# A change to a kernel

A Trainium2 kernel in raw Bass. Each change is traced through the code before it is run; then its result is given, and at the end why.

## The inputs

From the reference program:

~~~python
D_MODEL = 1024
BATCH = 1
SEQ = 512
DEPTH = 1
LRU_HEADS = 8
LRU_BLOCK = D_MODEL // 8
D_LRU = LRU_HEADS * LRU_BLOCK
CONV_GROUPS = 4
D_CONV = CONV_GROUPS * (D_MODEL // 8)
D_MIX = D_LRU + D_CONV
D_IN = 2 * D_LRU + 3 * D_CONV
IN_SPLITS = (D_LRU, 2 * D_LRU, 2 * D_LRU + D_CONV, 2 * D_LRU + 2 * D_CONV)
LRU_CONV_W = 4
LRU_PADS = ((LRU_CONV_W - 1, 0), (0, LRU_CONV_W - 1))
LRU_C = 8.0
SHORT_CONV_W = 3
PEER_HEADS = 8
PEER_QDIM = 256
PEER_HALF = PEER_QDIM // 2
N_KEYS = 128
N_EXPERTS = N_KEYS * N_KEYS
PEER_TOPK = 16
PEER_CHUNK = 128
LN_EPS = 1e-5
RMS_EPS = 1e-6
ALPHA = (2.0 * DEPTH) ** 0.25
BETA = (8.0 * DEPTH) ** -0.25
kernel_name = "hymba_griffin_shortconv_peer_encoder_block"
_drawn_inputs = setup_inputs
def setup_inputs(seed: int = 0) -> dict:
    key = jax.random.key(seed)
    ks = jax.random.split(key, 28)
    f32 = jnp.float32
    L = DEPTH
    def nrm(k, shape, scale):
        return jax.random.normal(k, shape, f32) * scale
    a0 = jax.random.uniform(ks[10], (L, 2, D_LRU), f32, minval=0.9, maxval=0.999)
    p = a0 ** (1.0 / LRU_C)
    lam = jnp.log(p) - jnp.log1p(-p)
    return {
        "x": nrm(ks[0], (BATCH, SEQ, D_MODEL), 1.0),
        "ln_emb_g": 1.0 + nrm(ks[1], (D_MODEL,), 0.02),
        "ln_emb_b": nrm(ks[2], (D_MODEL,), 0.02),
        "w_in": nrm(ks[3], (L, D_MODEL, D_IN), D_MODEL ** -0.5),
        "lru_conv_w": nrm(ks[4], (L, 2, LRU_CONV_W, D_LRU), LRU_CONV_W ** -0.5),
        "lru_conv_b": nrm(ks[5], (L, 2, D_LRU), 0.01),
        "lru_wa": nrm(ks[6], (L, 2, LRU_HEADS, LRU_BLOCK, LRU_BLOCK), LRU_BLOCK ** -0.5),
        "lru_ba": nrm(ks[7], (L, 2, D_LRU), 0.01),
        "lru_wx": nrm(ks[8], (L, 2, LRU_HEADS, LRU_BLOCK, LRU_BLOCK), LRU_BLOCK ** -0.5),
        "lru_bx": nrm(ks[9], (L, 2, D_LRU), 0.01),
        "lru_lambda": lam,
        "conv_w": nrm(ks[11], (L, SHORT_CONV_W, D_CONV), SHORT_CONV_W ** -0.5),
        "norm_lru_g": 1.0 + nrm(ks[12], (L, D_LRU), 0.02),
        "norm_conv_g": 1.0 + nrm(ks[13], (L, D_CONV), 0.02),
        "w_out": nrm(ks[14], (L, D_MIX, D_MODEL), BETA * D_MIX ** -0.5),
        "ln1_g": 1.0 + nrm(ks[15], (L, D_MODEL), 0.02),
        "ln1_b": nrm(ks[16], (L, D_MODEL), 0.02),
        "peer_wq": nrm(ks[17], (L, D_MODEL, PEER_HEADS * PEER_QDIM), D_MODEL ** -0.5),
        "peer_k1": nrm(ks[18], (L, N_KEYS, PEER_HALF), PEER_HALF ** -0.5),
        "peer_k2": nrm(ks[19], (L, N_KEYS, PEER_HALF), PEER_HALF ** -0.5),
        "peer_u": nrm(ks[20], (L, N_EXPERTS, D_MODEL), D_MODEL ** -0.5),
        "peer_v": nrm(ks[21], (L, N_EXPERTS, D_MODEL), BETA),
        "ln2_g": 1.0 + nrm(ks[22], (L, D_MODEL), 0.02),
        "ln2_b": nrm(ks[23], (L, D_MODEL), 0.02),
    }
def setup_inputs(seed=0):
    import zlib
    import numpy as np
    out = dict(_drawn_inputs(seed))
    spreads = {}
    factors = {'lru_ba': 20.279, 'lru_bx': 6.741, 'norm_conv_g': 2.694, 'ln2_g': 7.967, 'ln2_b': 8.217}
    for name, (base, spread) in spreads.items():
        noise = np.random.default_rng([zlib.crc32(name.encode()), seed]).standard_normal(out[name].shape)
        drawn = base * np.exp(spread * noise) if base else spread * noise
        out[name] = __import__('jax').numpy.asarray(drawn.astype(out[name].dtype))
    for name, factor in factors.items():
        out[name] = (out[name] * factor).astype(out[name].dtype)
    return out
~~~

## The kernel

This version passes the check below. Parts that the changes do not touch are left out, as marked.

~~~python
from contextlib import ExitStack
import numpy as np
import concourse.bass as bass
from concourse import mybir
F32 = mybir.dt.float32
F32R = mybir.dt.float32r
BF16 = mybir.dt.bfloat16
U32 = mybir.dt.uint32
ALU = mybir.AluOpType
ACT = mybir.ActivationFunctionType
AX = mybir.AxisListType
P = 128
T, D = 512, 1024
TB, KD = T // P, D // P
HALF_D = D // 2
HEADS = 8
CONV = 4
MIX = HEADS + CONV
D_IN = 2 * D + 3 * CONV * P
LRU_W, SHORT_W = 4, 3
PAD = LRU_W - 1
LRU_C = 8.0
QH, TOPK = 8, 16
KEYS = 128
SLOTS = QH * TOPK
LN_EPS, RMS_EPS = 1e-5, 1e-6
ALPHA = 2.0 ** 0.25
NEG = -3.0e38
DT = TB
DTOK = DT * P
LAG = [-1, 0, 1, 2]
QC = 2 * QH
EXTRA = 2
PER_TB = EXTRA + 16
MADE = QC + DT * PER_TB
PC_CONVW, PC_CONVB, PC_BA, PC_BX, PC_LAM = 0, 64, 80, 96, 112
PC_SHORT, PC_GLRU, PC_GCONV = 0, 12, 20
COL_X, COL_GATE, COL_CB, COL_CC, COL_CX = 0, HEADS, 2 * HEADS, 2 * HEADS + CONV, 2 * HEADS + 2 * CONV
class Chain:
    def __init__(self, eng, sem):
        self.eng, self.sem, self.n = eng, sem, 0
    def __call__(self, ins):
# ... lines 43 to 45 left out
def after(eng, sem, count):
    if not isinstance(count, int) or count > 0:
        eng.wait_ge(sem, count)
def build(nc, a, out, gates_dram, act_dram):
    ctx = ExitStack()
    with ctx:
        sem = lambda name: ctx.enter_context(nc.semaphore(name))
        sb = lambda name, shape, dt=F32: ctx.enter_context(nc.sbuf_tensor(name, shape, dt))
        bank = [ctx.enter_context(nc.psum_tensor(f"bank{i}", [P, 512], F32)) for i in range(8)]
        h = sb("h", [P, TB, D])
        ident = sb("ident", [P, P])
        ones = sb("ones", [P, P])
        iota = sb("iota", [P, KEYS])
        small = sb("small", [P, 8])
        mixer(nc, a, sem, bank, h, ident, ones, iota, small)
        xhi = sb("xhi", [P, KD, T], F32R)
        xlo = sb("xlo", [P, KD, T], F32R)
        acts = ActPipeline(nc, a, sem, sb, bank, ident, xhi, xlo)
        with ExitStack() as rs:
            rb = lambda name, shape, dt=F32: rs.enter_context(nc.sbuf_tensor(name, shape, dt))
            top = rb("top", [P, TB, QH, TOPK])
            pos = rb("pos", [P, TB, QH, TOPK], U32)
            key = rb("key", [P, TB, QH, 2, TOPK], U32)
            queries(nc, a, sem, bank, h, ident, xhi, xlo, acts, act_dram, top, pos, key)
            gates(nc, sem, bank, ident, iota, acts, act_dram, top, pos, key, gates_dram)
        experts(nc, a, sem, bank, h, small, acts, act_dram, gates_dram, out)
def mixer(nc, a, sem, bank, h, ident, ones, iota, small):
    V, S, G = nc.vector, nc.scalar, nc.gpsimd
    with ExitStack() as st:
        sb = lambda name, shape, dt=F32: st.enter_context(nc.sbuf_tensor(name, shape, dt))
        hT = sb("hT", [P, KD, T])
        NW = 4
# ... lines 78 to 123 left out
        HX, HC = HEADS, 2 * HEADS
# ... lines 125 to 129 left out
            def _(sp_eng):
                eng = sp_eng
                for tb in range(TB):
                    eng.dma_start(h[:, tb, :], a["x"][0, tb * P:(tb + 1) * P, :]).then_inc(x_loaded[tb], 16)
                for n, c in enumerate(order):
                    if n >= NW:
                        eng.wait_ge(z_done, n - NW + 1)
                    eng.dma_start(wbuf[n % NW][:, :, :],
                                  a["w_in"][0, :, c * P:(c + 1) * P].rearrange("(k p) c -> p k c", p=P)
                                  ).then_inc(w_loaded[n % NW], 16)
                    if n == 12:
                        eng.dma_start(wo[:, :, :], a["w_out"][0].rearrange("(k p) n -> p k n", p=P)
                                      ).then_inc(wo_loaded, 16)
# ... lines 143 to 432 left out
class ActPipeline:
    UB = 4
    def __init__(self, nc, a, sem, sb, bank, ident, xhi, xlo):
        self.nc, self.bank, self.ident, self.xhi, self.xlo = nc, bank, ident, xhi, xlo
        self.rows = a["peer_u"][0]
        self.raw = [sb(f"u_raw{i}", [P, D]) for i in range(self.UB)]
        self.hi = [sb(f"ut_hi{i}", [P, KD, P], F32R) for i in range(2)]
        self.lo = [sb(f"ut_lo{i}", [P, KD, P], F32R) for i in range(2)]
        self.gel = sb("gel", [P, 2, DTOK])
        self.loaded = [sem(f"u_loaded{i}") for i in range(self.UB)]
# ... lines 443 to 455 left out
    def turn(self, eng, m, r, loads):
        raw = self.raw[r % self.UB]
        eng.wait_ge(self.loaded[r % self.UB], 16 * loads)
        for half in range(2):
            after(eng, self.lo_ready, 2 * m + half - 1)
            for k in range(4):
                j = 4 * half + k
                ins = self.nc.tensor.transpose(self.bank[half][:, k * P:(k + 1) * P], raw[:, j * P:(j + 1) * P],
                                               self.ident[:, :])
            ins.then_inc(self.turned, 1)
    def product(self, eng, m, r):
        eng.wait_ge(self.lo_ready, 2 * m + 2)
        after(eng, self.ready, m - 1)
        i = 0
        for k in range(KD):
            for u, x in ((self.hi, self.xhi), (self.hi, self.xlo), (self.lo, self.xhi)):
                ins = self.nc.tensor.matmul(self.bank[2 + r % 2][:, 0:DTOK], u[r % 2][:, k, :], x[:, k, 0:DTOK],
                                            start=(i == 0), stop=(i == 3 * KD - 1))
                i += 1
        ins.then_inc(self.done, 1)
    def upper(self, eng, m, r):
        after(eng, self.done, m - 1)
        for half in range(2):
            eng.wait_ge(self.turned, 2 * m + half + 1)
            self.nc.scalar.activation(self.hi[r % 2][:, 4 * half:4 * half + 4, :],
                                      self.bank[half].rearrange("p (k e) -> p k e", k=4),
                                      ACT.Copy).then_inc(self.hi_ready, 1)
    def gelu(self, eng, m, r):
        eng.wait_ge(self.done, m + 1)
        self.nc.scalar.activation(self.gel[:, r % 2, :], self.bank[2 + r % 2][:, 0:DTOK], ACT.Gelu).then_inc(self.ready, 1)
# ... lines 486 to 488 left out
    def lower(self, eng, m, r):
        for half in range(2):
            at = (slice(None), slice(4 * half, 4 * half + 4), slice(None))
            eng.wait_ge(self.hi_ready, 2 * m + half + 1)
            self.nc.vector.tensor_tensor(out=self.lo[r % 2][at], in0=self.bank[half].rearrange("p (k e) -> p k e", k=4),
                                         in1=self.hi[r % 2][at].bitcast(F32), op=ALU.subtract).then_inc(self.lo_ready, 1)
def queries(nc, a, sem, bank, h, ident, xhi, xlo, acts, act_dram, top, pos, key):
    V, S, G = nc.vector, nc.scalar, nc.gpsimd
    UB = acts.UB
    with ExitStack() as st:
        sb = lambda name, shape, dt=F32: st.enter_context(nc.sbuf_tensor(name, shape, dt))
        NW = 3
# ... lines 501 to 518 left out
            def _(eng):
                def load_wq(n):
                    after(eng, wq_lo_ready, n - NW + 1)
                    eng.dma_start(wq[n % NW][:, :, :],
                                  a["peer_wq"][0, :, n * P:(n + 1) * P].rearrange("(k p) c -> p k c", p=P)
                                  ).then_inc(wq_loaded[n % NW], 16)
                for n in range(NW):
                    load_wq(n)
                eng.dma_start(keys[:, 0, :], a["peer_k1"][0]).then_inc(keys_loaded, 16)
                eng.dma_start(keys[:, 1, :], a["peer_k2"][0]).then_inc(keys_loaded, 16)
                for m in range(UB):
                    acts.load(eng, m, m)
                for n in range(QC):
                    if n + NW < QC:
                        load_wq(n + NW)
                    acts.load_ahead(eng, n, n)
                    acts.store(eng, n, n, act_dram)
            @block.scalar
            def _(eng):
                def wq_upper(n):
                    eng.wait_ge(wq_loaded[n % NW], 16 * (n // NW + 1))
                    after(eng, q_done, n - 1)
                    S.activation(wq_hi[n % 2][:, :, :], wq[n % NW][:, :, :], ACT.Copy).then_inc(wq_hi_ready, 1)
                wq_upper(0)
                for i in range(2 * TB):
                    tb, half = i // 2, i % 2
                    eng.wait_ge(t_done, i + 1)
                    S.activation(xhi[:, 4 * half:4 * half + 4, tb * P:(tb + 1) * P],
                                 bank[half].rearrange("p (k t) -> p k t", k=4), ACT.Copy).then_inc(x_hi_ready, 1)
                wq_upper(1)
                eng.wait_ge(kt_done, 1)
                S.activation(keysT[:, :, :], bank[6][:, 0:2 * P].rearrange("p (s k) -> p s k", s=2),
                             ACT.Copy).then_inc(kt_ready, 1)
                acts.upper(eng, 0, 0)
                for n in range(QC):
                    eng.wait_ge(q_done, n + 1)
                    after(eng, s_done, n - 1)
                    S.activation(qT[:, n % 2, :], bank[4 + n % 2][:, :], ACT.Copy).then_inc(qT_ready, 1)
                    if n + 2 < QC:
                        wq_upper(n + 2)
                    acts.upper(eng, n + 1, n + 1)
                    acts.gelu_to_store(eng, n, n, n // 2)
            @block.gpsimd
            def _(eng):
                for n in range(QC):
                    eng.wait_ge(wq_hi_ready, n + 1)
                    G.tensor_tensor(out=wq_lo[n % 2][:, :, :], in0=wq[n % NW][:, :, :],
                                    in1=wq_hi[n % 2][:, :, :].bitcast(F32), op=ALU.subtract).then_inc(wq_lo_ready, 1)
# ... lines 567 to 637 left out
                                             in1=best[:, 1, :, :].unsqueeze(2).broadcast_to(shape), op=ALU.add))
                        link(top16(lambda tb: cand[:, tb, :, :].rearrange("p a b -> p (a b)"), lambda tb: crep[:, tb, :],
                                   lambda tb: top[:, tb, q, :], lambda tb: pos[:, tb, q, :]))
def gates(nc, sem, bank, ident, iota, acts, act_dram, top, pos, key, gates_dram):
    V, S = nc.vector, nc.scalar
    NT = 4
    PER = 4
    LOOPS = P // (2 * NT * PER)
    STEPS = P // NT
    UB = acts.UB
    first_of = lambda tb: QC + tb * PER_TB
    with ExitStack() as st:
        sb = lambda name, shape, dt=F32: st.enter_context(nc.sbuf_tensor(name, shape, dt))
        stage = sb("stage", [P, KEYS, P])
# ... lines 652 to 656 left out
        sel = sb("sel", [P, 3, SLOTS])
        ex = sb("ex", [P, QH, TOPK])
        total = sb("total", [P, QH])
        selT = sb("selT", [P, 3, P])
        first = sb("first", [P, 2, NT, KEYS])
        second = sb("second", [P, 2, NT, KEYS])
        chain, less_max, exp_ready, sel_ready, selT_done, selT_ready = (sem(n) for n in (
            "dve_chain_gates", "less_max", "exp_ready", "sel_ready", "sel_transposed", "selT_ready"))
        hot_ready, g_done, g_copied, g_stored = (sem(n) for n in (
            "one_hot_ready", "g_done", "g_copied", "g_stored"))
        def beside(eng, tb, step):
            base = first_of(tb)
            for j in range(EXTRA):
                step(base + j, base + j, None, None)
            with eng.Fori(0, LOOPS) as it:
                for j in range(PER):
                    step(base + EXTRA + it * PER + j, base + EXTRA + j, it, j)
        def turn_of(base, it, r, m):
            return r // UB + 1 if it is None else r // UB + 1 + it
        with nc.Block() as block:
            @block.vector
            def _(eng):
                link = Chain(eng, chain)
                link(V.tensor_copy(iotab[:, :], iota[:, 0:TOPK]))
                def select(tb):
                    p_in = pos[:, tb, :, :].rearrange("p q k -> p (q k)")
                    V.tensor_scalar(out=place[:, 0, :], in0=p_in, scalar1=4, scalar2=None, op0=ALU.logical_shift_right)
                    V.tensor_scalar(out=place[:, 1, :], in0=p_in, scalar1=TOPK - 1, scalar2=None, op0=ALU.bitwise_and)
                    link(V.tensor_copy(keyf[:, :, :, :], key[:, tb, :, :, :]))
                    link(V.tensor_copy(placef[:, :, :], place[:, :, :]))
                    after(eng, selT_done, tb)
                    for side in range(2):
                        flat = hit[:, :, :, :].rearrange("p q k j -> p (q k) j")
                        shape = [P, SLOTS, TOPK]
                        link(V.tensor_tensor(out=flat, in0=placef[:, side, :].unsqueeze(2).broadcast_to(shape),
                                             in1=iotab[:, :].unsqueeze(1).broadcast_to(shape), op=ALU.is_equal))
                        link(V.tensor_tensor(out=hit[:, :, :, :], in0=hit[:, :, :, :],
                                             in1=keyf[:, :, side, :].unsqueeze(2).broadcast_to([P, QH, TOPK, TOPK]),
                                             op=ALU.mult))
                        link(V.tensor_reduce(sel[:, side, :], flat, AX.X, ALU.add))
                    shape = [P, QH, TOPK]
                    V.tensor_tensor(out=ex[:, :, :], in0=top[:, tb, :, :], in1=top[:, tb, :, 0:1].broadcast_to(shape),
                                    op=ALU.subtract).then_inc(less_max, 1)
                    eng.wait_ge(exp_ready, tb + 1)
                    link(V.tensor_reduce(total[:, :], ex[:, :, :], AX.X, ALU.add))
                    link(V.reciprocal(total[:, :], total[:, :]))
                    V.tensor_tensor(out=sel[:, 2, :].rearrange("p (q k) -> p q k", q=QH), in0=ex[:, :, :],
                                    in1=total[:, :].unsqueeze(2).broadcast_to(shape), op=ALU.mult).then_inc(sel_ready, 1)
                for tb in range(DT):
                    select(tb)
                    def step(m, r, it, j):
                        acts.lower(eng, m + 1, r + 1)
                        if it is None:
                            return
                        if isinstance(j, int) and j == 0:
                            eng.wait_ge(selT_ready, tb + 1)
                        for u in range(2):
                            n = tb * STEPS + it * (2 * PER) + (2 * j + u)
                            t = it * (2 * PER * NT) + (2 * j + u) * NT
                            eng.wait_ge(g_done, n + 1)
                            shape = [P, NT, KEYS]
                            V.tensor_tensor(out=second[:, u, :, :], in0=iota[:, :].unsqueeze(1).broadcast_to(shape),
                                            in1=selT[:, 1, bass.ds(t, NT)].unsqueeze(2).broadcast_to(shape),
                                            op=ALU.is_equal)
                            for q in range(NT):
                                ins = V.tensor_scalar(out=first[:, u, q, :], in0=iota[:, :],
                                                      scalar1=selT[:, 0, bass.ds(t + q, 1)],
                                                      scalar2=selT[:, 2, bass.ds(t + q, 1)], op0=ALU.is_equal, op1=ALU.mult)
                            ins.then_inc(hot_ready, 1)
                    beside(eng, tb, step)
            @block.scalar
            def _(eng):
                eng.sem_inc(g_copied, 2)
                for tb in range(DT):
                    eng.wait_ge(less_max, tb + 1)
                    S.activation(ex[:, :, :], ex[:, :, :], ACT.Exp).then_inc(exp_ready, 1)
                    def step(m, r, it, j):
                        base = first_of(tb) + EXTRA
                        if it is None:
                            stores = m // 2
                        else:
                            stores = it * (PER // 2) + (base + j) // 2
                        acts.upper(eng, m + 1, r + 1)
                        if it is None and m == base - 1:
                            eng.wait_ge(selT_done, tb + 1)
                            after(eng, hot_ready, tb * STEPS)
                            S.activation(selT[:, :, :], bank[6][:, 0:3 * P].rearrange("p (a t) -> p a t", a=3),
                                         ACT.Copy).then_inc(selT_ready, 1)
                            after(eng, g_stored, 16 * tb)
                        if it is not None:
                            for u in range(2):
                                n = tb * STEPS + it * (2 * PER) + (2 * j + u)
                                t = it * (2 * PER * NT) + (2 * j + u) * NT
                                eng.wait_ge(g_done, n + 3)
                                S.activation(stage[:, :, bass.ds(t, NT)],
                                             bank[4 + u].rearrange("p (t i) -> p i t", t=NT),
                                             ACT.Copy).then_inc(g_copied, 1)
                        acts.gelu_to_store(eng, m, r, stores)
                    beside(eng, tb, step)
            @block.tensor
            def _(eng):
                eng.sem_inc(g_done, 2)
                for tb in range(DT):
                    def step(m, r, it, j):
                        base = first_of(tb) + EXTRA
                        acts.turn(eng, m + 1, r + 1, (m + 1) // UB + 1 if it is None else it + (r + 1) // UB + 1)
                        acts.product(eng, m, r)
                        if it is None and m == base - 1:
                            eng.wait_ge(sel_ready, tb + 1)
                            after(eng, selT_ready, tb)
                            for i in range(3):
                                ins = nc.tensor.transpose(bank[6][:, i * P:(i + 1) * P], sel[:, i, :], ident[:, :])
                            ins.then_inc(selT_done, 1)
                        if it is None:
                            return
                        for u in range(2):
                            n = tb * STEPS + it * (2 * PER) + (2 * j + u)
                            eng.wait_ge(hot_ready, n + 1)
                            eng.wait_ge(g_copied, n + 1)
                            for q in range(NT):
                                ins = nc.tensor.matmul(bank[4 + u][:, q * KEYS:(q + 1) * KEYS], second[:, u, q, :],
                                                       first[:, u, q, :], start=True, stop=True)
                            ins.then_inc(g_done, 1)
                    beside(eng, tb, step)
            @block.sync
            def _(eng):
                for tb in range(DT):
                    def step(m, r, it, j):
                        acts.load_ahead(eng, m, r)
                        acts.store(eng, m, r, act_dram)
                    beside(eng, tb, step)
                    eng.wait_ge(g_copied, (tb + 1) * STEPS + 2)
                    eng.dma_start(gates_dram[:, :, tb * P:(tb + 1) * P].rearrange("i j t -> j i t"),
                                  stage[:, :, :]).then_inc(g_stored, 16)
                eng.wait_ge(g_stored, 16 * DT)
                for i in range(2):
                    eng.wait_ge(acts.stored[i], 16 * (MADE // 2))
def experts(nc, a, sem, bank, h, small, acts, act_dram, gates_dram, out):
    V, S, G = nc.vector, nc.scalar, nc.gpsimd
    GC = acts.UB
    NG, STORED = KEYS // GC, MADE // GC
    LIVE = NG - STORED
    with ExitStack() as st:
        sb = lambda name, shape, dt=F32: st.enter_context(nc.sbuf_tensor(name, shape, dt))
        v_raw = [sb(f"v_raw{i}", [P, D]) for i in range(GC)]
        g_in = [sb(f"g_in{i}", [P, DTOK]) for i in range(GC)]
# ... lines 803 to 814 left out
        a_loaded = [sem(f"a_loaded{i}") for i in range(GC)]
        w_made, w_hi_ready, w_lo_ready, v_hi_ready, v_lo_ready = (sem(n) for n in (
            "w_made", "w_hi_ready", "w_lo_ready", "v_hi_ready", "v_lo_ready"))
        y_done, y_added = sem("y_pair_done"), sem("y_added")
        ln2_loaded, var_ready, rstd_ready, norm_ready, out_ready, stored = (sem(n) for n in (
            "ln2_loaded", "var2_ready", "rstd2_ready", "norm2_ready", "out_ready", "out_stored"))
        chain, pool_chain = sem("dve_chain_experts"), sem("pool_chain_experts")
        def groups(eng, group):
            group(0, True, first=True)
            with eng.Fori(1, LIVE - 1) as s:
                group(s, True)
            group(LIVE - 1, True, last_live=True)
            with eng.Fori(LIVE, NG) as s:
                group(s, False)
        v_rows = a["peer_v"][0]
        g_rows = gates_dram.rearrange("i j t -> (i j) t")
        with nc.Block() as block:
            @block.sync
            def _(eng):
                def rows(block_no):
                    return bass.ds(block_no * P, P) if not isinstance(block_no, int) else slice(
                        block_no * P, (block_no + 1) * P)
# ... lines 837 to 869 left out
            @block.tensor
            def _(eng):
                mm = nc.tensor.matmul
                def group(s, live, first=False, last_live=False):
                    for c in range(GC if live else 0):
                        m, r = MADE + s * GC + c, MADE + c
                        if not (last_live and c == GC - 1):
                            acts.turn(eng, m + 1, r + 1, s + (r + 1) // GC + 1)
                        acts.product(eng, m, r)
                    for tb in range(DT):
                        pair = s * DT + tb
                        par = tb % 2
                        after(eng, y_added, s * DT + LAG[tb])
                        for c in range(GC):
                            if tb == 0:
                                eng.wait_ge(v_lo_ready, s * GC + c + 1)
                                eng.wait_ge(w_lo_ready, s * GC + c + 1)
                            for w, v, begins, ends in ((w_hi, v_hi, c == 0, False), (w_hi, v_lo, False, False),
                                                       (w_lo, v_hi, False, c == GC - 1)):
                                for i in range(2):
                                    ins = mm(bank[4 + 2 * par + i][:, :], w[c][:, tb * P:(tb + 1) * P],
                                             v[c][:, i * HALF_D:(i + 1) * HALF_D], start=begins, stop=ends)
                        ins.then_inc(y_done, 1)
                groups(eng, group)
            @block.scalar
            def _(eng):
                def group(s, live, first=False, last_live=False):
                    for c in range(GC):
                        n = s * GC + c
                        m, r = MADE + n, MADE + c
                        if live and not (last_live and c == GC - 1):
                            acts.upper(eng, m + 1, r + 1)
                        eng.wait_ge(v_loaded[c], 16 * (s + 1))
                        if c == 0:
                            after(eng, y_done, s * DT)
                        S.activation(v_hi[c][:, :], v_raw[c][:, :], ACT.Copy).then_inc(v_hi_ready, 1)
                        if live:
                            after(eng, w_made, n - 1)
                            acts.gelu(eng, m, r)
                        eng.wait_ge(w_made, n + 1)
                        S.activation(w_hi[c][:, :], w32[:, c % 2, :], ACT.Copy).then_inc(w_hi_ready, 1)
                groups(eng, group)
            @block.gpsimd
            def _(eng):
                with eng.Fori(0, NG) as s:
                    for c in range(GC):
                        eng.wait_ge(v_hi_ready, s * GC + c + 1)
                        G.tensor_tensor(out=v_lo[c][:, :], in0=v_raw[c][:, :], in1=v_hi[c][:, :].bitcast(F32),
                                        op=ALU.subtract).then_inc(v_lo_ready, 1)
                link = Chain(eng, pool_chain)
                eng.wait_ge(ln2_loaded, 32)
                for tb in range(TB):
                    eng.wait_ge(var_ready, tb + 1)
                    link(G.tensor_tensor(out=rs[:, tb, :], in0=mv[:, tb, 1:2], in1=small[:, 2:3], op=ALU.add))
                    G.tensor_tensor(out=rs[:, tb, :], in0=rs[:, tb, :], in1=small[:, 0:1],
                                    op=ALU.pow).then_inc(rstd_ready, 1)
                    eng.wait_ge(norm_ready, tb + 1)
                    link(G.tensor_tensor(out=h[:, tb, :], in0=h[:, tb, :], in1=ln[:, 0, :], op=ALU.mult))
                    G.tensor_tensor(out=h[:, tb, :], in0=h[:, tb, :], in1=ln[:, 1, :], op=ALU.add).then_inc(out_ready, 1)
            @block.vector
            def _(eng):
                def group(s, live, first=False, last_live=False):
                    for c in range(GC):
                        n = s * GC + c
                        m, r = MADE + n, MADE + c
                        if live:
                            if not (last_live and c == GC - 1):
                                acts.lower(eng, m + 1, r + 1)
                            eng.wait_ge(acts.ready, m + 1)
                            act = acts.gel[:, c % 2, :]
                        else:
                            eng.wait_ge(a_loaded[c], 16 * (s - (LIVE - 1)))
                            act = a_in[c][:, :]
                        eng.wait_ge(g_loaded[c], 16 * (s + 1))
                        V.tensor_tensor(out=w32[:, c % 2, :], in0=act, in1=g_in[c][:, :],
                                        op=ALU.mult).then_inc(w_made, 1)
                        eng.wait_ge(w_hi_ready, n + 1)
                        V.tensor_tensor(out=w_lo[c][:, :], in0=w32[:, c % 2, :], in1=w_hi[c][:, :].bitcast(F32),
                                        op=ALU.subtract).then_inc(w_lo_ready, 1)
                    after(eng, y_added, s * DT)
                    for tb in range(DT):
                        eng.wait_ge(y_done, s * DT + tb + 1)
                        for i in range(2):
                            blk = h[:, tb, i * HALF_D:(i + 1) * HALF_D]
                            ins = V.scalar_tensor_tensor(out=blk, in0=blk, scalar=ALPHA if first else 1.0,
                                                         in1=bank[4 + 2 * (tb % 2) + i][:, :], op0=ALU.mult, op1=ALU.add)
                        ins.then_inc(y_added, 1)
                groups(eng, group)
                link = Chain(eng, chain)
                eng.wait_ge(y_added, NG * DT)
                for tb in range(TB + 1):
                    if tb < TB:
                        for i in range(2):
                            ins = V.bn_stats(bn[:, tb, i, :], h[:, tb, i * HALF_D:(i + 1) * HALF_D])
                        link(ins)
                        V.bn_aggr(mv[:, tb, :], bn[:, tb, :, :].rearrange("p a b -> p (a b)")).then_inc(var_ready, 1)
                    if tb:
                        eng.wait_ge(rstd_ready, tb)
                        V.tensor_scalar(out=h[:, tb - 1, :], in0=h[:, tb - 1, :], scalar1=mv[:, tb - 1, 0:1],
                                        scalar2=rs[:, tb - 1, :], op0=ALU.subtract, op1=ALU.mult).then_inc(norm_ready, 1)
_INS = ["x", "ln_emb_g", "ln_emb_b", "w_in", "lru_conv_w", "lru_conv_b", "lru_wa", "lru_ba", "lru_wx", "lru_bx",
        "lru_lambda", "conv_w", "norm_lru_g", "norm_conv_g", "w_out", "ln1_g", "ln1_b",
        "peer_wq", "peer_k1", "peer_k2", "peer_u", "peer_v", "ln2_g", "ln2_b"]
def kernel(**inputs):
# ... lines 974 to 977 left out
    for name in _INS:
        v = np.ascontiguousarray(inputs[name])
        arrays[f"in_{name}"] = v
        args[name] = nc.dram_tensor(f"in_{name}", v.shape, F32, kind="ExternalInput").ap()
    out = nc.dram_tensor("out_0", (1, T, D), F32, kind="ExternalOutput").ap()
    gates_dram = nc.dram_tensor("gate_matrix", (KEYS, KEYS, DTOK), F32, kind="Internal").ap()
    act_dram = nc.dram_tensor("activations", (MADE * P, DTOK), F32, kind="Internal").ap()
# ... lines 985 to 988 left out
~~~

## The check

Each version is built for the chip and then run in the instruction-level simulator with its race detector on. The run must end, and the outputs must be finite and agree with the reference within bounds. A version can fail by a data race, a semaphore race, a deadlock, NaN or inf, wrong values, a read of memory that it has not written, or a refusal by the build. The simulator fills memory that was never written with NaN and refuses most reads of bytes that still belong to an earlier tile. The race detector takes semaphore waits and drains, with what follows from them, as order. Queue order serves between TensorE's matmuls and transposes, except in the row-tile case below; on another engine it does not order a compute instruction's write after an earlier compute instruction's read, whatever the distance. It also counts as data races, when nothing orders them, two engines on one PSUM bank and 32-partition quadrant, reads included; two matmuls from different row tiles of one tiling mode into one bank and quadrant; and two Pool instructions in which different Q7 cores both read or both write the same 16 partitions, the cores being counted from each operand's start partition. A wait on an engine's compute instruction covers its earlier compute instructions. Most reads of SBUF or PSUM bytes last written under another tensor's name are refused, padding included.

## Change 1, to the kernel above

~~~diff
--- before.py
+++ after.py
@@ -6,6 +6,7 @@
 F32R = mybir.dt.float32r
 BF16 = mybir.dt.bfloat16
 U32 = mybir.dt.uint32
+I32 = mybir.dt.int32
 ALU = mybir.AluOpType
 ACT = mybir.ActivationFunctionType
 AX = mybir.AxisListType
@@ -26,13 +27,13 @@
 LN_EPS, RMS_EPS = 1e-5, 1e-6
 ALPHA = 2.0 ** 0.25
 NEG = -3.0e38
-DT = TB
+DT = TB - 1
 DTOK = DT * P
-LAG = [-1, 0, 1, 2]
 QC = 2 * QH
 EXTRA = 2
 PER_TB = EXTRA + 16
-MADE = QC + DT * PER_TB
+MADE = QC + EXTRA + DT * PER_TB
+RING = 4
 PC_CONVW, PC_CONVB, PC_BA, PC_BX, PC_LAM = 0, 64, 80, 96, 112
 PC_SHORT, PC_GLRU, PC_GCONV = 0, 12, 20
 COL_X, COL_GATE, COL_CB, COL_CC, COL_CX = 0, HEADS, 2 * HEADS, 2 * HEADS + CONV, 2 * HEADS + 2 * CONV
@@ -61,14 +62,15 @@
         xhi = sb("xhi", [P, KD, T], F32R)
         xlo = sb("xlo", [P, KD, T], F32R)
         acts = ActPipeline(nc, a, sem, sb, bank, ident, xhi, xlo)
+        far = GatherPath(nc, a, sem, sb, h[:, DT, :])
         with ExitStack() as rs:
             rb = lambda name, shape, dt=F32: rs.enter_context(nc.sbuf_tensor(name, shape, dt))
             top = rb("top", [P, TB, QH, TOPK])
             pos = rb("pos", [P, TB, QH, TOPK], U32)
             key = rb("key", [P, TB, QH, 2, TOPK], U32)
             queries(nc, a, sem, bank, h, ident, xhi, xlo, acts, act_dram, top, pos, key)
-            gates(nc, sem, bank, ident, iota, acts, act_dram, top, pos, key, gates_dram)
-        experts(nc, a, sem, bank, h, small, acts, act_dram, gates_dram, out)
+            gates(nc, sem, bank, ident, iota, acts, far, act_dram, top, pos, key, gates_dram)
+        experts(nc, a, sem, bank, h, small, acts, far, act_dram, gates_dram, out)
 def mixer(nc, a, sem, bank, h, ident, ones, iota, small):
     V, S, G = nc.vector, nc.scalar, nc.gpsimd
     with ExitStack() as st:
@@ -492,6 +494,56 @@
             eng.wait_ge(self.hi_ready, 2 * m + half + 1)
             self.nc.vector.tensor_tensor(out=self.lo[r % 2][at], in0=self.bank[half].rearrange("p (k e) -> p k e", k=4),
                                          in1=self.hi[r % 2][at].bitcast(F32), op=ALU.subtract).then_inc(self.lo_ready, 1)
+class GatherPath:
+    def __init__(self, nc, a, sem, sb, x):
+        self.nc, self.x = nc, x
+        self.tables = (a["peer_u"][0], a["peer_v"][0])
+        self.tile = [sb(f"gathered{i}", [P, D]) for i in range(RING)]
+        self.index = [sb(f"row_index{i}", [P, 1], I32) for i in range(RING)]
+        self.rows = sb("expert_rows", [P, SLOTS], I32)
+        self.gate = sb("expert_gates", [P, SLOTS])
+        self.act = sb("expert_acts", [P, SLOTS])
+        self.gel = sb("expert_gelus", [P, SLOTS])
+        self.product = sb("gather_product", [P, D])
+        self.sum = [sb(f"gather_sum{i}", [P, D]) for i in range(2)]
+        self.listed, self.index_ready = sem("rows_listed"), sem("row_index_ready")
+        self.loaded = [sem(f"tile_gathered{i}") for i in range(RING)]
+        self.used, self.gelu_ready, self.weights_ready = sem("tile_used"), sem("gather_gelu"), sem("gather_weights")
+    def start(self, eng, kind, q, j):
+        nc, r = self.nc, j % RING
+        k = q - kind * SLOTS
+        if not (isinstance(q, int) and q < RING):
+            eng.wait_ge(self.used, q - RING + 2)
+        nc.gpsimd.tensor_copy(self.index[r][:, :], self.rows[:, bass.ds(k, 1)]).then_inc(self.index_ready, 1)
+        eng.wait_ge(self.index_ready, 2 * q + 1)
+        eng.sem_inc(self.index_ready, 1)
+        nc.gpsimd.indirect_dma_start(out=self.tile[r][:, :], out_offset=None, in_=self.tables[kind],
+                                     in_offset=bass.IndirectOffsetOnAxis(ap=self.index[r][:, 0:1], axis=0),
+                                     ).then_inc(self.loaded[r], 16)
+    def use(self, eng, kind, q, j, loads):
+        V, r = self.nc.vector, j % RING
+        k = q - kind * SLOTS
+        eng.wait_ge(self.loaded[r], 16 * loads)
+        eng.wait_ge(self.used, q + 1 - kind)
+        if kind == 0:
+            ins = V.scalar_tensor_tensor(out=self.product[:, :], in0=self.tile[r][:, :], scalar=1.0, in1=self.x,
+                                         op0=ALU.mult, op1=ALU.mult, accum_out=self.act[:, bass.ds(k, 1)])
+        else:
+            y = self.sum[j % 2][:, :]
+            ins = V.scalar_tensor_tensor(out=y, in0=self.tile[r][:, :], scalar=self.gate[:, bass.ds(k, 1)], in1=y,
+                                         op0=ALU.mult, op1=ALU.add)
+        ins.then_inc(self.used, 1)
+    def weigh(self, eng):
+        V = self.nc.vector
+        eng.wait_ge(self.gelu_ready, 1)
+        V.tensor_tensor(out=self.gate[:, :], in0=self.gate[:, :], in1=self.gel[:, :], op=ALU.mult)
+        for y in self.sum:
+            ins = V.memset(y[:, :], 0.0)
+        ins.then_inc(self.weights_ready, 1)
+        eng.wait_ge(self.weights_ready, 1)
+    def gelu(self, eng):
+        eng.wait_ge(self.used, SLOTS + 1)
+        self.nc.scalar.activation(self.gel[:, :], self.act[:, :], ACT.Gelu).then_inc(self.gelu_ready, 1)
 def queries(nc, a, sem, bank, h, ident, xhi, xlo, acts, act_dram, top, pos, key):
     V, S, G = nc.vector, nc.scalar, nc.gpsimd
     UB = acts.UB
@@ -638,14 +690,14 @@
                                              in1=best[:, 1, :, :].unsqueeze(2).broadcast_to(shape), op=ALU.add))
                         link(top16(lambda tb: cand[:, tb, :, :].rearrange("p a b -> p (a b)"), lambda tb: crep[:, tb, :],
                                    lambda tb: top[:, tb, q, :], lambda tb: pos[:, tb, q, :]))
-def gates(nc, sem, bank, ident, iota, acts, act_dram, top, pos, key, gates_dram):
+def gates(nc, sem, bank, ident, iota, acts, far, act_dram, top, pos, key, gates_dram):
     V, S = nc.vector, nc.scalar
     NT = 4
     PER = 4
     LOOPS = P // (2 * NT * PER)
     STEPS = P // NT
     UB = acts.UB
-    first_of = lambda tb: QC + tb * PER_TB
+    first_of = lambda tb: QC + EXTRA + tb * PER_TB if tb >= 0 else QC
     with ExitStack() as st:
         sb = lambda name, shape, dt=F32: st.enter_context(nc.sbuf_tensor(name, shape, dt))
         stage = sb("stage", [P, KEYS, P])
@@ -668,11 +720,11 @@
             base = first_of(tb)
             for j in range(EXTRA):
                 step(base + j, base + j, None, None)
+            if tb < 0:
+                return
             with eng.Fori(0, LOOPS) as it:
                 for j in range(PER):
                     step(base + EXTRA + it * PER + j, base + EXTRA + j, it, j)
-        def turn_of(base, it, r, m):
-            return r // UB + 1 if it is None else r // UB + 1 + it
         with nc.Block() as block:
             @block.vector
             def _(eng):
@@ -684,7 +736,8 @@
                     V.tensor_scalar(out=place[:, 1, :], in0=p_in, scalar1=TOPK - 1, scalar2=None, op0=ALU.bitwise_and)
                     link(V.tensor_copy(keyf[:, :, :, :], key[:, tb, :, :, :]))
                     link(V.tensor_copy(placef[:, :, :], place[:, :, :]))
-                    after(eng, selT_done, tb)
+                    if tb < DT:
+                        after(eng, selT_done, tb)
                     for side in range(2):
                         flat = hit[:, :, :, :].rearrange("p q k j -> p (q k) j")
                         shape = [P, SLOTS, TOPK]
@@ -697,13 +750,21 @@
                     shape = [P, QH, TOPK]
                     V.tensor_tensor(out=ex[:, :, :], in0=top[:, tb, :, :], in1=top[:, tb, :, 0:1].broadcast_to(shape),
                                     op=ALU.subtract).then_inc(less_max, 1)
-                    eng.wait_ge(exp_ready, tb + 1)
+                    eng.wait_ge(exp_ready, 1 if tb == DT else tb + 2)
                     link(V.tensor_reduce(total[:, :], ex[:, :, :], AX.X, ALU.add))
                     link(V.reciprocal(total[:, :], total[:, :]))
-                    V.tensor_tensor(out=sel[:, 2, :].rearrange("p (q k) -> p q k", q=QH), in0=ex[:, :, :],
-                                    in1=total[:, :].unsqueeze(2).broadcast_to(shape), op=ALU.mult).then_inc(sel_ready, 1)
-                for tb in range(DT):
-                    select(tb)
+                    dst = far.gate[:, :] if tb == DT else sel[:, 2, :]
+                    ins = V.tensor_tensor(out=dst.rearrange("p (q k) -> p q k", q=QH), in0=ex[:, :, :],
+                                          in1=total[:, :].unsqueeze(2).broadcast_to(shape), op=ALU.mult)
+                    if tb == DT:
+                        link(V.scalar_tensor_tensor(out=far.rows[:, :], in0=sel[:, 0, :], scalar=float(KEYS),
+                                                    in1=sel[:, 1, :], op0=ALU.mult, op1=ALU.add))
+                        V.sem_inc(far.listed, 1)
+                        V.sem_inc(far.used, 1)
+                    else:
+                        ins.then_inc(sel_ready, 1)
+                for tb in range(-1, DT):
+                    select(DT if tb < 0 else tb)
                     def step(m, r, it, j):
                         acts.lower(eng, m + 1, r + 1)
                         if it is None:
@@ -723,12 +784,22 @@
                                                       scalar1=selT[:, 0, bass.ds(t + q, 1)],
                                                       scalar2=selT[:, 2, bass.ds(t + q, 1)], op0=ALU.is_equal, op1=ALU.mult)
                             ins.then_inc(hot_ready, 1)
+                        q = tb * LOOPS * PER + it * PER + j
+                        far.use(eng, 0, q, j, tb * LOOPS + 1 + it)
                     beside(eng, tb, step)
+            @block.gpsimd
+            def _(eng):
+                eng.wait_ge(far.listed, 1)
+                for j in range(RING):
+                    far.start(eng, 0, j, j)
+                with eng.Fori(1, DT * LOOPS) as it:
+                    for j in range(PER):
+                        far.start(eng, 0, it * PER + j, j)
             @block.scalar
             def _(eng):
                 eng.sem_inc(g_copied, 2)
-                for tb in range(DT):
-                    eng.wait_ge(less_max, tb + 1)
+                for tb in range(-1, DT):
+                    eng.wait_ge(less_max, tb + 2)
                     S.activation(ex[:, :, :], ex[:, :, :], ACT.Exp).then_inc(exp_ready, 1)
                     def step(m, r, it, j):
                         base = first_of(tb) + EXTRA
@@ -737,7 +808,7 @@
                         else:
                             stores = it * (PER // 2) + (base + j) // 2
                         acts.upper(eng, m + 1, r + 1)
-                        if it is None and m == base - 1:
+                        if it is None and tb >= 0 and m == base - 1:
                             eng.wait_ge(selT_done, tb + 1)
                             after(eng, hot_ready, tb * STEPS)
                             S.activation(selT[:, :, :], bank[6][:, 0:3 * P].rearrange("p (a t) -> p a t", a=3),
@@ -756,12 +827,12 @@
             @block.tensor
             def _(eng):
                 eng.sem_inc(g_done, 2)
-                for tb in range(DT):
+                for tb in range(-1, DT):
                     def step(m, r, it, j):
                         base = first_of(tb) + EXTRA
                         acts.turn(eng, m + 1, r + 1, (m + 1) // UB + 1 if it is None else it + (r + 1) // UB + 1)
                         acts.product(eng, m, r)
-                        if it is None and m == base - 1:
+                        if it is None and tb >= 0 and m == base - 1:
                             eng.wait_ge(sel_ready, tb + 1)
                             after(eng, selT_ready, tb)
                             for i in range(3):
@@ -780,22 +851,31 @@
                     beside(eng, tb, step)
             @block.sync
             def _(eng):
-                for tb in range(DT):
+                for tb in range(-1, DT):
                     def step(m, r, it, j):
                         acts.load_ahead(eng, m, r)
                         acts.store(eng, m, r, act_dram)
                     beside(eng, tb, step)
+                    if tb < 0:
+                        continue
                     eng.wait_ge(g_copied, (tb + 1) * STEPS + 2)
                     eng.dma_start(gates_dram[:, :, tb * P:(tb + 1) * P].rearrange("i j t -> j i t"),
                                   stage[:, :, :]).then_inc(g_stored, 16)
                 eng.wait_ge(g_stored, 16 * DT)
                 for i in range(2):
                     eng.wait_ge(acts.stored[i], 16 * (MADE // 2))
-def experts(nc, a, sem, bank, h, small, acts, act_dram, gates_dram, out):
+def experts(nc, a, sem, bank, h, small, acts, far, act_dram, gates_dram, out):
     V, S, G = nc.vector, nc.scalar, nc.gpsimd
     GC = acts.UB
     NG, STORED = KEYS // GC, MADE // GC
     LIVE = NG - STORED
+    U_FROM = DT * P // 8
+    UG, VG, VS = 8, 16, 4
+    mid = (SLOTS - U_FROM) // UG
+    v_left = SLOTS - (LIVE - mid) * VG
+    RUNS = [(0, mid, 0, UG, U_FROM), (mid, LIVE, 1, VG, SLOTS), (LIVE, LIVE + v_left // VS, 1, VS, 2 * SLOTS - v_left),
+            (LIVE + v_left // VS, NG, 1, 0, 2 * SLOTS)]
+    assert mid * UG == SLOTS - U_FROM and v_left % VS == 0 and 1 < mid < LIVE - 1 < NG - v_left // VS
     with ExitStack() as st:
         sb = lambda name, shape, dt=F32: st.enter_context(nc.sbuf_tensor(name, shape, dt))
         v_raw = [sb(f"v_raw{i}", [P, D]) for i in range(GC)]
@@ -815,17 +895,31 @@
         a_loaded = [sem(f"a_loaded{i}") for i in range(GC)]
         w_made, w_hi_ready, w_lo_ready, v_hi_ready, v_lo_ready = (sem(n) for n in (
             "w_made", "w_hi_ready", "w_lo_ready", "v_hi_ready", "v_lo_ready"))
-        y_done, y_added = sem("y_pair_done"), sem("y_added")
+        y_done, y_added, vw_used = sem("y_pair_done"), sem("y_added"), sem("v_and_w_used")
         ln2_loaded, var_ready, rstd_ready, norm_ready, out_ready, stored = (sem(n) for n in (
             "ln2_loaded", "var2_ready", "rstd2_ready", "norm2_ready", "out_ready", "out_stored"))
         chain, pool_chain = sem("dve_chain_experts"), sem("pool_chain_experts")
-        def groups(eng, group):
-            group(0, True, first=True)
-            with eng.Fori(1, LIVE - 1) as s:
-                group(s, True)
-            group(LIVE - 1, True, last_live=True)
-            with eng.Fori(LIVE, NG) as s:
-                group(s, False)
+        def groups(eng, group, between=lambda: None):
+            for begin, end, kind, count, q0 in RUNS:
+                def gathers(s):
+                    each = count // GC
+                    def beside(c):
+                        for i in range(c * each, (c + 1) * each):
+                            yield kind, (s - begin) * count + (q0 + i), i, \
+                                (s - begin) * (count // RING) + ((q0 + i) // RING + 1)
+                    return beside
+                if kind == 1 and begin == RUNS[1][0]:
+                    between()
+                live = begin < LIVE
+                lo, hi = begin + (begin == 0), end - (end == LIVE)
+                if begin == 0:
+                    group(0, True, gathers(0), first=True)
+                with eng.Fori(lo, hi) as s:
+                    group(s, live, gathers(s))
+                if end == LIVE:
+                    group(LIVE - 1, True, gathers(LIVE - 1), last_live=True)
+        def out_banks(tb, live):
+            return (4, 6, 4)[tb] if live else (2, 6, 4)[tb]
         v_rows = a["peer_v"][0]
         g_rows = gates_dram.rearrange("i j t -> (i j) t")
         with nc.Block() as block:
@@ -870,16 +964,14 @@
             @block.tensor
             def _(eng):
                 mm = nc.tensor.matmul
-                def group(s, live, first=False, last_live=False):
+                def group(s, live, gathers, first=False, last_live=False):
                     for c in range(GC if live else 0):
                         m, r = MADE + s * GC + c, MADE + c
                         if not (last_live and c == GC - 1):
                             acts.turn(eng, m + 1, r + 1, s + (r + 1) // GC + 1)
                         acts.product(eng, m, r)
                     for tb in range(DT):
-                        pair = s * DT + tb
-                        par = tb % 2
-                        after(eng, y_added, s * DT + LAG[tb])
+                        after(eng, y_added, s * DT + ((0, -1, 1)[tb] if live else tb + 1 - DT))
                         for c in range(GC):
                             if tb == 0:
                                 eng.wait_ge(v_lo_ready, s * GC + c + 1)
@@ -887,20 +979,24 @@
                             for w, v, begins, ends in ((w_hi, v_hi, c == 0, False), (w_hi, v_lo, False, False),
                                                        (w_lo, v_hi, False, c == GC - 1)):
                                 for i in range(2):
-                                    ins = mm(bank[4 + 2 * par + i][:, :], w[c][:, tb * P:(tb + 1) * P],
+                                    ins = mm(bank[out_banks(tb, live) + i][:, :], w[c][:, tb * P:(tb + 1) * P],
                                              v[c][:, i * HALF_D:(i + 1) * HALF_D], start=begins, stop=ends)
+                            if tb == DT - 1 and c < GC - 1:
+                                ins.then_inc(vw_used, 1)
                         ins.then_inc(y_done, 1)
                 groups(eng, group)
             @block.scalar
             def _(eng):
-                def group(s, live, first=False, last_live=False):
+                def group(s, live, gathers, first=False, last_live=False):
                     for c in range(GC):
                         n = s * GC + c
                         m, r = MADE + n, MADE + c
                         if live and not (last_live and c == GC - 1):
                             acts.upper(eng, m + 1, r + 1)
                         eng.wait_ge(v_loaded[c], 16 * (s + 1))
-                        if c == 0:
+                        if c < GC - 1:
+                            after(eng, vw_used, (s - 1) * (GC - 1) + c + 1)
+                        else:
                             after(eng, y_done, s * DT)
                         S.activation(v_hi[c][:, :], v_raw[c][:, :], ACT.Copy).then_inc(v_hi_ready, 1)
                         if live:
@@ -908,14 +1004,18 @@
                             acts.gelu(eng, m, r)
                         eng.wait_ge(w_made, n + 1)
                         S.activation(w_hi[c][:, :], w32[:, c % 2, :], ACT.Copy).then_inc(w_hi_ready, 1)
-                groups(eng, group)
+                groups(eng, group, between=lambda: far.gelu(eng))
             @block.gpsimd
             def _(eng):
-                with eng.Fori(0, NG) as s:
+                def group(s, live, gathers, first=False, last_live=False):
                     for c in range(GC):
+                        for kind, q, j, _ in gathers(c):
+                            far.start(eng, kind, q, j)
                         eng.wait_ge(v_hi_ready, s * GC + c + 1)
                         G.tensor_tensor(out=v_lo[c][:, :], in0=v_raw[c][:, :], in1=v_hi[c][:, :].bitcast(F32),
                                         op=ALU.subtract).then_inc(v_lo_ready, 1)
+                groups(eng, group)
+                eng.wait_ge(far.index_ready, 2 * 2 * SLOTS)
                 link = Chain(eng, pool_chain)
                 eng.wait_ge(ln2_loaded, 32)
                 for tb in range(TB):
@@ -928,13 +1028,16 @@
                     G.tensor_tensor(out=h[:, tb, :], in0=h[:, tb, :], in1=ln[:, 1, :], op=ALU.add).then_inc(out_ready, 1)
             @block.vector
             def _(eng):
-                def group(s, live, first=False, last_live=False):
+                def group(s, live, gathers, first=False, last_live=False):
                     for c in range(GC):
                         n = s * GC + c
                         m, r = MADE + n, MADE + c
                         if live:
                             if not (last_live and c == GC - 1):
                                 acts.lower(eng, m + 1, r + 1)
+                        for kind, q, j, loads in gathers(c):
+                            far.use(eng, kind, q, j, loads)
+                        if live:
                             eng.wait_ge(acts.ready, m + 1)
                             act = acts.gel[:, c % 2, :]
                         else:
@@ -952,10 +1055,13 @@
                         for i in range(2):
                             blk = h[:, tb, i * HALF_D:(i + 1) * HALF_D]
                             ins = V.scalar_tensor_tensor(out=blk, in0=blk, scalar=ALPHA if first else 1.0,
-                                                         in1=bank[4 + 2 * (tb % 2) + i][:, :], op0=ALU.mult, op1=ALU.add)
+                                                         in1=bank[out_banks(tb, live) + i][:, :], op0=ALU.mult, op1=ALU.add)
                         ins.then_inc(y_added, 1)
-                groups(eng, group)
+                groups(eng, group, between=lambda: far.weigh(eng))
                 link = Chain(eng, chain)
+                link(V.scalar_tensor_tensor(out=h[:, DT, :], in0=h[:, DT, :], scalar=ALPHA, in1=far.sum[0][:, :],
+                                            op0=ALU.mult, op1=ALU.add))
+                link(V.tensor_tensor(out=h[:, DT, :], in0=h[:, DT, :], in1=far.sum[1][:, :], op=ALU.add))
                 eng.wait_ge(y_added, NG * DT)
                 for tb in range(TB + 1):
                     if tb < TB:
~~~

### Trace

1. The hunks in order.
- Constants: `DT` 4 to 3, `DTOK` 384, `MADE` = 16+2+54 = 72, `RING` = 4; `LAG` goes.
- `build`: creates `far` before the `rs` stack, with `x` = `h[:, 3, :]`.
- `GatherPath`: four row tiles and indices, `rows`, `gate`, `act`, `gel`, `product`, two sums; semaphores `listed`, `index_ready`, `loaded[4]`, `used`, `gelu_ready`, `weights_ready`.
- `gates`: an extra pass `tb = -1` that selects token block 3, a Pool block, and `far.use` in each loop step.
- `experts`: `RUNS`, `out_banks`, `vw_used`, gathers in Pool and Vector, a final sum into `h[:, 3, :]`.

2. Does the tiling of the 128 slots close? `LOOPS` = 128/32 = 4, so `gates` uses 3·4·4 = 48 = `U_FROM`. `mid` = 80/8 = 10, `LIVE` = 32-18 = 14, `v_left` = 128-4·16 = 64. `RUNS` is (0,10,0,8,48), (10,14,1,16,128), (14,30,1,4,192), (30,32,1,0,256). The assert holds: 1<10<13<16. Each count and q0 is a multiple of 4, so `i % 4` equals `q % 4`, and loads = q//4+1. Group 13 begins at q = 128+48 = 176 and ends at 191. The closures are used before the loop variables move. Exact.

3. Are the activation indices right? `first_of` is 16, 18, 36, 54, each even; `m-r` is 4·it, so buffer parity holds. At tb=-1 the steps are m=16, 17, continuing the 16 made in `queries`. The last m is 71. Final `stored` is 16·36 each. `gelu_to_store`, `load` and `load_ahead` are partly left out; their arguments keep the old relations.

4. Does `select(DT)` race or deadlock? Its `less_max` goes to 1; Scalar at tb=-1 waits for 1; Vector waits `exp_ready` 1. For tb=0, both wait for 2. `far.gate` is written without an increment, but the following linked instruction covers it if Chain waits as its uses suggest (its `__call__` is left out). That link also separates the reads of `sel` and `ex` from their overwrite in `select(0)`. `listed` is raised afterward, and Pool waits for it before reading `rows`. The row number is i·128+j, matching `"i j t -> (i j) t"`; fp32 is exact below 16384.

5. Can the ring overwrite a live tile? `used` begins at 1. Use q ends with q+2. `start` q waits for q-2, which is the end of use q-4; that use waited on `loaded[r]`, so the index and tile are free and only one DMA is on that semaphore. q=4 waits for 2, q=128 for 126, q=255 for 253. `index_ready`: copy 0 gives 1, wait 1, sem_inc gives 2; copy 1 gives 3. The last wait of 512 equals 2·256. The copy completes before the DMA is issued, as the Trainium skill demands of Pool work waiting on a semaphore. Closed.

6. Vector hazards inside `use`. Kind 0 waits q+1, the previous use, so `product` is safe. Kind 1 waits q, the end of use q-2; the sums alternate with j%2, so that is the last use of the same sum. The first kind-1 uses follow `weights_ready`, which covers gate multiplication and both memsets. Scalar's `gelu` waits 129, all of `act`. The Trainium skill warns that DVE order does not make a read after write safe; these waits supply it. Whether `accum_out` on this form adds along the row is a builder matter not printed; the use reads as a dot product.

7. Can gathers deadlock the groups? In group 10, Pool at c=0 starts 128..131 needing `used` 126..129, already available. At c=1, q=132 needs 130 from Vector's c=0 uses, which precede Vector's waits there. Pool then needs `v_hi_ready`, which Scalar gives after `vw_used` of the former group. The between steps: Scalar waits for 129 from group 9, Vector waits for that gelu. No cycle.

8. Output banks. Live (4,6,4): tb0 waits 3s, the previous tb2; tb1 waits 3s-1; tb2 waits 3s+1, this tb0. Dead (2,6,4): waits 3s-2, 3s-1, 3s, each that bank's last adder. At s=14 bank 2 was read by gelu: PE's first matmul waits `w_lo_ready` 57, after Vector's wait on the last `acts.ready`. Different bank pairs thereafter; collision closed.

9. `vw_used` gets 3 per group, from each c<3's last matmul at tb=2. Scalar waits (s-1)·3+c+1; s=1, c=0 gives 1. c=3 retains `y_done` 3s. s=0 counts are not positive and are skipped. `v_lo` follows `v_hi_ready`, `w_lo` follows `w_hi_ready`, so all four buffers inherit the wait.

10. Space in `gates`, bytes per partition: h and constants 17,952; xhi/xlo 32,768; acts 35,840; far about 30,848 with padded indices; top/pos/key 8,192; stage 65,536; printed gates tensors 11,808. Sum 202,944. The left-out lines hold `iotab`, `place`, `placef`, `keyf`, `hit`. All fp32 would be about 11,328, giving 214,272, above the limit of about 208 KiB. With bf16 operands, as the separate copy `iotab` and these exact small integers suggest, they need about 6,176, giving 209,120, which fits. The declarations are left out, so this remains a risk. `experts` sums to near 203,000 from visible shapes, with some declarations left out.

11. The end: sums read by Vector follow later `w_made`/`w_hi_ready` round trips, hence after uses 254 and 255. `h[:, 3, :]` has no other writer in groups. Its two updates are linked before `bn_stats`. The sync block in `experts` is mostly left out; whether it calls `groups` cannot be seen, and its text is unchanged.

12. No visible hunk fails. The riskiest access is the ring tile overwritten by the indirect DMA, closed by `eng.wait_ge(self.used, q - RING + 2)`. Residual doubts are space in `gates`, then the accumulator's meaning. The forecast is a pass.

Verdict before the run: it passes the check (chance of passing: 77 in 100).

### Result

The version passed the check.

## Why change 1 passed

A near version failed with a data race:

~~~text
RaceCondition: Single-core race (core 0)
WRITE(gather_product) without proper synchronization with prior op WRITE(gather_product) which is DVE instruction #855, but this WRITE is only synchronized with DVE instructions through #854.
[cut]
~~~

From that version to this one:

~~~diff
--- before.py
+++ after.py
@@ -513,5 +513,6 @@
         nc, r = self.nc, j % RING
         k = q - kind * SLOTS
-        after(eng, self.used, q - RING + 1)
+        if not (isinstance(q, int) and q < RING):
+            eng.wait_ge(self.used, q - RING + 2)
         nc.gpsimd.tensor_copy(self.index[r][:, :], self.rows[:, bass.ds(k, 1)]).then_inc(self.index_ready, 1)
         eng.wait_ge(self.index_ready, 2 * q + 1)
@@ -524,6 +525,5 @@
         k = q - kind * SLOTS
         eng.wait_ge(self.loaded[r], 16 * loads)
-        if kind == 1:
-            eng.wait_ge(self.used, q - 1)
+        eng.wait_ge(self.used, q + 1 - kind)
         if kind == 0:
             ins = V.scalar_tensor_tensor(out=self.product[:, :], in0=self.tile[r][:, :], scalar=1.0, in1=self.x,
@@ -543,5 +543,5 @@
         eng.wait_ge(self.weights_ready, 1)
     def gelu(self, eng):
-        eng.wait_ge(self.used, SLOTS)
+        eng.wait_ge(self.used, SLOTS + 1)
         self.nc.scalar.activation(self.gel[:, :], self.act[:, :], ACT.Gelu).then_inc(self.gelu_ready, 1)
 def queries(nc, a, sem, bank, h, ident, xhi, xlo, acts, act_dram, top, pos, key):
@@ -761,4 +761,5 @@
                                                     in1=sel[:, 1, :], op0=ALU.mult, op1=ALU.add))
                         V.sem_inc(far.listed, 1)
+                        V.sem_inc(far.used, 1)
                     else:
                         ins.then_inc(sel_ready, 1)
~~~

`product` is one buffer, rewritten by every kind-0 use, although the printed code never reads it. Here `V.sem_inc(far.used, 1)` seeds `used` at 1, so use q leaves it at q+2. `eng.wait_ge(self.used, q + 1 - kind)` then makes kind-0 use q wait for q+1, the value left by use q-1. Use 0 is met by the seed. For kind 1 the same line waits for q, the end of use q-2, which from q = 130 on is the last writer of the same alternating sum; the first two kind-1 uses follow `weights_ready`, which covers the memsets.

In the near version `use` waited on `used` for kind 1 only; a kind-0 use waited on its tile's `loaded` alone, which orders the gather and not the previous Vector write. The message says so: a write of `gather_product` after the write by DVE #855, synchronized with DVE only through #854. It names the pair's buffer and the earlier write; the later one is likely the next kind-0 use.

The deciding rule comes from the message: two Vector writes of the same bytes need a wait or an explicit drain between them, queue order not being enough for the checker. Whether the near version harms a chip is not shown; `product` is scratch, and the Trainium skill's stale-data measurement concerns reads after writes.

The trace in hindsight. The forecast was right. Step 6 decided it: "Kind 0 waits q+1, the previous use, so `product` is safe", resting on step 5's "`used` begins at 1". The last step instead named the ring tile as riskiest, while the near run broke on `product`. No step's conclusion is false, but step 7's "which precede Vector's waits there" is too broad: in a live group the `hi_ready` wait of `acts.lower` stands before the uses; the run shows no deadlock from it. Step 10's space doubt rested on left-out declarations and a bf16 guess; the pass shows that the build found room. Step 6's doubt whether `accum_out` sums along the row is settled for the simulator by the agreeing values. Step 4 relied on the unseen `__call__`, step 3 on partly left-out helpers, and step 11 left open whether the sync block calls `groups`; the pass leaves no visible fault from these in the simulator.

To carry over. When Vector instructions repeatedly write one scratch output, even one that nothing reads, check for a wait on the previous writer; a wait on each input's DMA does not by itself supply it. If a seed shifts the semaphore's count, recompute the waits on it.
